# A change to a kernel

A Trainium2 kernel in raw Bass. Each change is traced through the code before it is run; then its result is given, and at the end why.

## The inputs

From the reference program:

~~~python
D_MODEL = 1024
BATCH = 1
SEQ = 128
DEPTH = 1
DEC_BATCH = 1
DEC_SEQ = 1024
PAST_LEN = 128
GRID_W = 64
EPS = 1e-6
NEG_INF = -1e30
N_BRANCH = 3
MIX_W = D_MODEL // 2
M_HEADS = 4
M_DH = MIX_W // M_HEADS
M_CHUNK = 128
C_GROUPS = 4
C_DG = MIX_W // C_GROUPS
C_CHUNK = 128
A_HEADS = 8
A_KV = 2
A_GROUP = A_HEADS // A_KV
A_DH = MIX_W // A_HEADS
A_KVW = A_KV * A_DH
WINDOW = 128
A_BLOCK = 128
ROPE_BASE = 10000.0
ROPE_AXIS = A_DH // 2
ROPE_FREQS = ROPE_AXIS // 2
N_KEYS = 128
N_EXPERTS = N_KEYS * N_KEYS
PEER_HEADS = 8
PEER_DK = 256
PEER_TOPK = 16
PEER_BLOCK = 128
IN_W = 7 * MIX_W + 4 * M_HEADS + 2 * A_KVW
kernel_name = 'hybrid_mlstm_gmlp_swa_peer_diffusion_step'
~~~

The reference program's inputs, by name, type and shape:

~~~text
x_prompt: float32 [1, 128, 1024]
x_sample: float32 [1, 1024, 1024]
cache_k: float32 [1, 1, 128, 2, 64]
cache_v: float32 [1, 1, 128, 2, 64]
state_C: float32 [1, 1, 2, 4, 128, 128]
state_n: float32 [1, 1, 2, 4, 128]
state_m: float32 [1, 1, 2, 4]
c: float32 [1, 1024]
c_ctx: float32 [1024]
w_ada: float32 [1, 1024, 6144]
b_ada: float32 [1, 6144]
g_norm1: float32 [1, 1024]
g_norm2: float32 [1, 1024]
w_in: float32 [1, 1024, 3856]
b_gates_m: float32 [1, 4, 4]
g_mlstm: float32 [1, 4, 128]
w_spatial: float32 [1, 4, 128, 128]
b_spatial: float32 [1, 4, 128]
sink: float32 [1, 8]
w_branch: float32 [1, 3, 512, 1024]
w_merge: float32 [1, 1024, 3072]
b_merge: float32 [1, 3072]
w_out: float32 [1, 1024, 1024]
w_peer_q: float32 [1, 1024, 2048]
peer_keys: float32 [1, 8, 2, 128, 128]
peer_u: float32 [1, 16384, 1024]
peer_v: float32 [1, 16384, 1024]
g_final: float32 [1024]
~~~

## The kernel

This version passes the check below. Parts that the changes do not touch are left out, as marked.

~~~python
from contextlib import ExitStack
import numpy as np
import concourse.bass as bass
from concourse import mybir
F32 = mybir.dt.float32
U32 = mybir.dt.uint32
# ... lines 7 to 12 stand in the diff
LAT = 8
TILES = 1 + LAT
EPS = 1e-6
MIX = D // 2
MH, MD = 4, 128
AH, AKV, AD = 8, 2, 64
IN_W = 7 * MIX + 4 * MH + 2 * AKV * AD
NEXP = 16384
PH, TOPK = 8, 16
PICKS = PH * TOPK
HP = 2 * PH
# ... lines 24 to 28 left out
        self.eng, self.sem, self.base, self.n, self.i, self.per = eng, sem, 0, 0, None, 0
# ... lines 30 to 37 left out
    def link(self, ins):
        ins.then_inc(self.sem, 1)
        self.n += 1
        self.eng.wait_ge(self.sem, self.value())
# ... lines 42 to 45 left out
def group_rows(h):
    kv = h // (AH // AKV)
    return slice(kv * AD, (kv + 1) * AD)
# ... lines 49 to 93 left out
def modulate(nc, T, keep):
    NB = MOD_FIRST
    with nc.cleanup_on_exit(), ExitStack() as ctx:
        sb = lambda n, s, d=F32: ctx.enter_context(nc.sbuf_tensor(n, s, d))
        sem = nc.alloc_semaphore
# ... lines 99 to 109 left out
        def _(sp):
            sp.dma_start(cond[:, 0, :], T["c_ctx"].rearrange("(k p) -> p k", p=P), allow_slow_non_contiguous=True).then_inc(cond_in, 16)
            sp.dma_start(cond[:, 1, :], T["c"][0].rearrange("(k p) -> p k", p=P), allow_slow_non_contiguous=True).then_inc(cond_in, 16)
            sp.dma_start(mod[:], T["b_ada"][:, 0:MOD_FIRST * 512].to_broadcast([2, MOD_FIRST * 512])).then_inc(bias_in, 16)
# ... lines 114 to 144 left out
        def _(dve):
            dve.wait_ge(bias_in, 16)
            with dve.Fori(0, NB // 2) as i:
                for u in range(2):
                    dve.wait_ge(prod, 2 * i + u + 1)
                    at = (2 * i + u) * 512
                    nc.vector.tensor_tensor(cols(mod, at, 512), ps[u][0:2, :], cols(mod, at, 512),
                                            ALU.add).then_inc(mod_done, 1)
def load_norm_rows(sp, T, scale_t, shift_t, gain_t, row, sc_col, sh_col, gain, done):
    sp.dma_start(scale_t, T["mod"][row:row + 1, sc_col * D:(sc_col + 1) * D].to_broadcast([P, D])).then_inc(done, 16)
    sp.dma_start(shift_t, T["mod"][row:row + 1, sh_col * D:(sh_col + 1) * D].to_broadcast([P, D])).then_inc(done, 16)
    sp.dma_start(gain_t, gain.to_broadcast([P, D])).then_inc(done, 16)
def project(nc, T, keep):
    with nc.cleanup_on_exit(), ExitStack() as ctx:
        sb = lambda n, s, d=F32: ctx.enter_context(nc.sbuf_tensor(n, s, d))
        sem = nc.alloc_semaphore
# ... lines 161 to 200 left out
        step = sem("pj_dve_step")
# ... lines 202 to 217 left out
        def _(sp):
# ... lines 219 to 222 left out
            sp.dma_start(gb[:], T["b_gates_m"].rearrange("a g h -> a (g h)").to_broadcast([P, 16])).then_inc(small_in, 16)
# ... lines 224 to 248 left out
        def _(pool):
# ... lines 250 to 259 left out
            for tile_, col in ((scale1, 1), (shift1, 0)):
                pool.dma_start(tile_[:], T["mod"][1:2, col * D:(col + 1) * D].to_broadcast([P, D])).then_inc(rows2_in, 16)
# ... lines 262 to 387 left out
        def _(dve):
# ... lines 389 to 394 left out
            def norm(t):
                dve.wait_ge(ss_done, t + 1)
                nc.vector.tensor_scalar(ss[:, 1:2], ss[:, 0:1], 1.0 / D, EPS, ALU.mult, ALU.add).then_inc(ms_done, 1)
                dve.wait_ge(rstd_done, t + 1)
                s.link(nc.vector.scalar_tensor_tensor(out=h[:], in0=x[:], scalar=ss[:, 2:3], in1=scale1[:], op0=ALU.mult, op1=ALU.mult))
                nc.vector.tensor_tensor(h[:], h[:], shift1[:], ALU.add).then_inc(h_done, 1)
            def tile(t, final=False):
# ... lines 402 to 410 left out
                heads = qka[:, 0:640].rearrange("p (h d) -> p h d", h=10)
                if is_first(t):
                    nc.vector.tensor_copy(paired(qr[:, 0:8, :]), heads[:, 0:8, :].rearrange("p (b a) d -> p b a d", b=2))
                    nc.vector.tensor_copy(qr[:, 8:10, :], heads[:, 8:10, :]).then_inc(qr_done, 1)
                else:
# ... lines 416 to 427 left out
                    nc.vector.tensor_tensor(qr[:, 8:10, :], rot_c[:, 8:10, :], turned_s[:, 8:10, :], ALU.add).then_inc(qr_done, 1)
                dve.wait_ge(ssv_done, t + 1)
                nc.vector.tensor_scalar(ss[:, 4:5], ss[:, 3:4], 1.0 / MIX, EPS, ALU.mult, ALU.add).then_inc(msv_done, 1)
# ... lines 431 to 457 left out
def mlstm(nc, T, keep):
    W = MD + 1
# ... lines 460 to 462 left out
    with nc.cleanup_on_exit(), ExitStack() as ctx:
        sb = lambda n, s, d=F32: ctx.enter_context(nc.sbuf_tensor(n, s, d))
        sem = nc.alloc_semaphore
# ... lines 466 to 523 left out
        step = sem("ml_dve_step")
        block = ctx.enter_context(nc.Block())
        def order(eng, cell, between=None, steps=None):
# ... lines 527 to 542 left out
        def _(sp):
# ... lines 544 to 574 left out
            for q in range(NM):
                sp.dma_start(mod_rows[q], T["b_ada"][:, (MOD_FIRST + q) * 512:(MOD_FIRST + q + 1) * 512].to_broadcast([2, 512])).then_inc(mod_bias_in, 16)
# ... lines 577 to 596 left out
        def _(pool):
# ... lines 598 to 604 left out
            for q in range(NM):
                pool.wait_ge(mod_read, q + 1)
                nc.gpsimd.tensor_tensor(mod_rows[q], mod_raw[:, q % 2, :], mod_rows[q], ALU.add).then_inc(mod_done, 1)
# ... lines 608 to 743 left out
        def _(dve):
# ... lines 745 to 748 left out
            nc.vector.tensor_tensor(log_f[:], log_f[:], tmp[:], ALU.subtract).then_inc(f_done, 1)
# ... lines 750 to 765 left out
            nc.vector.tensor_tensor(g[:], li[:], b[:], ALU.subtract).then_inc(g_done, 1)
# ... lines 767 to 803 left out
            def exponent(s, d, t):
# ... lines 805 to 807 left out
                nc.vector.scalar_tensor_tensor(out=arg[:].rearrange("p (h n) -> p h n", h=MH), in0=ps[0][:].rearrange("p (h n) -> p h n", h=MH),
                                               scalar=-1.0, in1=causal[:, d, :].unsqueeze(1).to_broadcast([P, MH, P]),
                                               op0=ALU.mult, op1=ALU.add).then_inc(arg_done, 1)
            def cell(s, n, d, t, following):
# ... lines 812 to 821 left out
                nc.vector.tensor_tensor(vw[:], v1[d][:], wt[:, :, e:e + 1].to_broadcast([P, MH, W]), ALU.mult).then_inc(vw_done, 1)
# ... lines 823 to 859 left out
def attend(nc, T, keep):
    with nc.cleanup_on_exit(), ExitStack() as ctx:
        sb = lambda n, s, d=F32: ctx.enter_context(nc.sbuf_tensor(n, s, d))
        sem = nc.alloc_semaphore
# ... lines 864 to 892 left out
        step, gain_done = sem("at_dve_step"), sem("at_gain_done")
# ... lines 894 to 902 left out
        def _(sp):
# ... lines 904 to 908 left out
            sp.dma_start(sink, T["sink"].to_broadcast([P, AH])).then_inc(small_in, 16)
# ... lines 910 to 912 left out
            sp.dma_start(gm[:], T["g_mlstm"].rearrange("a h n -> a (h n)").to_broadcast([P, MIX])).then_inc(gm_in, 16)
# ... lines 914 to 928 left out
            for n, c in enumerate((2, 4, 3)):
# ... lines 930 to 952 left out
        def _(pe):
# ... lines 954 to 1000 left out
            for u in range(NH + 1):
# ... lines 1002 to 1007 left out
                for q, (at, kind, n) in enumerate(turns):
# ... lines 1009 to 1011 left out
        def _(act):
# ... lines 1013 to 1028 left out
            for u in range(NH + 1):
# ... lines 1030 to 1038 left out
                for q, (at, kind, n) in enumerate(turns):
# ... lines 1040 to 1045 left out
            for q, (at, kind, n) in enumerate(turns):
# ... lines 1047 to 1049 left out
        def _(dve):
            s_ = Steps(dve, step)
            dve.wait_ge(small_in, 48)
            dve.wait_ge(win_in[0], 16)
            def softmax(u):
# ... lines 1055 to 1060 left out
                s_.link(nc.vector.tensor_tensor(sm[u % 2][:, 0:w], ps_s[u % 3][:, 0:w], mask(u), ALU.add))
                s_.link(nc.vector.tensor_reduce(top[:, at:at + 1], sm[u % 2][:, 0:w], AX_X, ALU.max))
# ... lines 1063 to 1065 left out
            def squares(m):
                s_.link(nc.vector.tensor_tensor(hs[:], hd[:, 0, m * MIX:(m + 1) * MIX], hd[:, 1, m * MIX:(m + 1) * MIX], ALU.add))
                s_.link(nc.vector.tensor_tensor(sq[:], hs[:], hs[:], ALU.mult))
                s_.link(nc.vector.tensor_reduce(ms[:], sq[:].rearrange("p (h n) -> p h n", h=MH), AX_X, ALU.add))
                nc.vector.tensor_scalar(ms[:], ms[:], 1.0 / MD, EPS, ALU.mult, ALU.add).then_inc(ms_done, 1)
            def mixed(m):
                dve.wait_ge(rstd_done, m + 1)
                s_.link(nc.vector.tensor_tensor(hs[:].rearrange("p (h n) -> p h n", h=MH), hs[:].rearrange("p (h n) -> p h n", h=MH),
                                                rstd[:].unsqueeze(2).to_broadcast([P, MH, MD]), ALU.mult))
# ... lines 1075 to 1078 left out
            def differ(t):
                part = slice(t % 2 * AH, t % 2 * AH + AH)
                nc.vector.tensor_tensor(es[:, part], sink, top[:, part], ALU.subtract).then_inc(diff_done, 1)
            def mixed_a(t):
                part = slice(t % 2 * AH, t % 2 * AH + AH)
                dve.wait_ge(es_done, t + 1)
                s_.link(nc.vector.tensor_tensor(rec[:, part], es[:, part], total[:, part], ALU.add))
# ... lines 1086 to 1089 left out
                nc.vector.tensor_tensor(ya.rearrange("p (h n) -> p h n", h=AH), ps_o[:].rearrange("p (h n) -> p h n", h=AH),
                                        rec[:, part].unsqueeze(2).to_broadcast([P, AH, AD]), ALU.mult).then_inc(ya_done, 1)
            for u in range(NH):
# ... lines 1093 to 1096 left out
                if h in (1, 3, 5):
                    squares(GT * t + h // 2)
                if h in (2, 4, 6):
                    mixed(GT * t + h // 2 - 1)
                if h == AH - 1:
# ... lines 1102 to 1108 stand in the diff
        self.hold = sb(f"{name}_hold", [P, 2])
        self.v16 = sb(f"{name}_v16", [P, 2, TOPK])
        self.i16 = sb(f"{name}_i16", [P, 2, TOPK], U32)
        self.i16f = sb(f"{name}_i16f", [P, 2, TOPK])
        self.cand = sb(f"{name}_cand", [P, TOPK, TOPK])
        self.vs = sb(f"{name}_vs", [P, TOPK])
        self.ic = sb(f"{name}_ic", [P, TOPK], U32)
        self.part = sb(f"{name}_part", [P, 2, TOPK], U32)
        self.partf = sb(f"{name}_partf", [P, 2, TOPK])
        self.oh = sb(f"{name}_oh", [P, 2, TOPK, TOPK])
        self.e12 = sb(f"{name}_e12", [P, 2, TOPK])
    def top16(self, link, rows, values, indices):
        nc = self.nc
        carry = lambda: nc.vector.memset(self.hold[:, 0:1], 0.0)
# ... lines 1123 to 1140 left out
        link(last)
    def counted(self, dve, step, number, done):
        count = [number * PICK + done]
        def link(ins):
            ins.then_inc(step, 1)
# ... lines 1146 to 1183 stand in the diff
    s_.link(nc.vector.reciprocal(tot[:], tot[:]))
    s_.link(nc.vector.tensor_tensor(gw, heads, tot[:].unsqueeze(2).to_broadcast([P, PH, TOPK]), ALU.mult))
GROUPS = ((0, 1, 2), (3, 4, 5), (6, 7, 8))
NG, GT = len(GROUPS), len(GROUPS[0])
GN = GT * P
NM, NO, NQ = 3 * DC, DC, HP
W = 5
# ... lines 1191 to 1196 left out
def load_unit(sp, T, keep, s, unit):
    kind, g, j = unit
    slot, into = keep.w_or_v[:, (s % W) * 1536:(s % W + 1) * 1536], keep.unit_in[s % W]
    if kind == "merge":
        blk, br = j // 3, j % 3
        at = br * D + blk * P
        sp.dma_start(slot[:, 0:D].rearrange("p (k n) -> p k n", k=DC),
                     T["w_merge"][0, :, at:at + P].rearrange("(k p) n -> p k n", p=P)).then_inc(into, 16)
        sp.dma_start(slot[:, D:D + MIX].rearrange("p (k n) -> p k n", k=4),
                     T["w_branch"][0, br, :, blk * P:(blk + 1) * P].rearrange("(k p) n -> p k n", p=P)).then_inc(into, 16)
    elif kind == "out":
        b, kp = j // 4, j % 4
        sp.dma_start(slot[:, 0:D].rearrange("p (k n) -> p k n", k=2),
                     T["w_out"][0, 2 * kp * P:(2 * kp + 2) * P, b * 512:(b + 1) * 512].rearrange("(k p) n -> p k n", p=P)).then_inc(into, 16)
    else:
        sp.dma_start(slot[:, 0:D].rearrange("p (k n) -> p k n", k=DC),
                     T["w_peer_q"][0, :, j * P:(j + 1) * P].rearrange("(k p) n -> p k n", p=P)).then_inc(into, 16)
def load_states(sp, T, keep, g, i):
    t, at = GROUPS[g][i], i * 20 * P
# ... lines 1216 to 1218 left out
    at = i * 20 * P + D + MIX
    sp.dma_start(keep.act_or_u[:, at:at + 2 * MIX], T["yt"][GROUPS[g][i]]).then_inc(keep.group_in, 16)
def load_row(sp, T, r, dst, c, into):
    sp.dma_start(dst, T["mod"][r:r + 1, c * D:(c + 1) * D].to_broadcast([P, D])).then_inc(into, 16)
def tail(nc, T, keep):
    GATHER = (0, 5, 6, 7, 8)
    DENSE = (1, 2, 3, 4)
# ... lines 1226 to 1228 left out
    ND = len(DENSE)
    NTOK = ND * P
    NCH = NEXP // P
    GC, OCT, BLK, HB = 4, 8, 16, 4
# ... lines 1233 to 1235 left out
    R = 8
    ROWS = 2 * PICKS
    NROW = len(GATHER) * ROWS
    pick_slot = ([40, 42, 44, 46, 48, 50, 52, 53] + [54, 55, 56, 57, 59, 60, 61, 62] + [63, 65, 66, 67, 68, 69, 70, 71]
                 + [88, 90, 92, 94, 96, 98, 99, 100] + [101, 102, 104, 105, 106, 108, 109, 110] + [113, 114, 115, 116, 117, 118, 128, 130])
    pick_tile = [t for t in (0, 1, 2, 3, 4, 5) for _ in range(PH)]
# ... lines 1242 to 1248 stand in the diff
    RD = R + 2
    NX = (N0 + R) // R * R
    slot_of = [n % R if n < NX else (n - NX) % RD for n in range(NROW)]
    filled = [slot_of[:n + 1].count(slot_of[n]) for n in range(NROW)]
    last_in = [max([m for m in range(max(0, n - RD), n) if slot_of[m] == slot_of[n]], default=-1) for n in range(NROW)]
# ... lines 1254 to 1272 left out
    PICK_GAP = 8
    pick_rows = {ROWS * (gi - 1) + 8 + 26 * j: (gi, j) for gi in range(2, len(GATHER)) for j in range(PH)}
    number_of = lambda gi, j: (ND + gi) * PH + j if gi else j
    def place(s):
        return GROUPS[units[s][1]]
    with nc.cleanup_on_exit(), ExitStack() as ctx:
        sb = lambda n, s, d=F32: ctx.enter_context(nc.sbuf_tensor(n, s, d))
        sem = nc.alloc_semaphore
# ... lines 1281 to 1309 left out
        heads = sb("tl_heads", [P, 4, 2, P])
# ... lines 1311 to 1313 left out
        picker = Picker(nc, sb, "tl_pk", keep.iota[:, 0:TOPK])
        e12 = [merged_or_w[:, 9 * GN + 3 * P:9 * GN + 5 * P].rearrange("p (a n) -> p a n", a=2), keep.spare[:, 0:2 * P].rearrange("p (a n) -> p a n", a=2)]
        exd = [w_or_v[:, W * 1536 + 3 * P:W * 1536 + 4 * P], keep.spare[:, 2 * P:3 * P]]
        gwd = keep.spare[:, 3 * P:4 * P].rearrange("p (h k) -> p h k", k=TOPK)
        minus = [keep.spare[:, (4 + b) * P:(5 + b) * P] for b in range(2)]
        pickt = [a.rearrange("p (a n) -> p a n", a=3) for a in (merged_or_w[:, 9 * GN:9 * GN + 3 * P], w_or_v[:, W * 1536:W * 1536 + 3 * P])]
        tot, gw = sb("tl_tot", [P, PH]), keep.spare2[:, 0:P].rearrange("p (h k) -> p h k", k=TOPK)
# ... lines 1321 to 1323 left out
        hold = sb("tl_hold", [P, 2])
# ... lines 1325 to 1335 left out
            sem(f"tl_{n}") for n in ("h_t", "h_out", "key_t", "key_out", "q_done", "qt_done", "s_done", "sc_done"))
        st_h2t = sem("tl_st_h2t")
        st_x1 = [sem(f"tl_st_x1{b}") for b in range(GT)]
        st_h2 = [sem(f"tl_st_h2{b}") for b in range(2)]
# ... lines 1340 to 1345 stand in the diff
        h2g_in, x1_in, x1d_in, h2t_in, end_in, gate2_in = (
            sem(f"tl_{n}") for n in ("h2g_in", "x1_in", "x1d_in", "h2t_in", "end_in", "gate2_in"))
        exd_in, exd_done, gwd_done, pk_t, pk_out, a_done, b_done, b_half, gm_done, g_out = (
            sem(f"tl_{n}") for n in ("exd_in", "exd_done", "gwd_done", "pk_t", "pk_out", "a_done", "b_done", "b_half", "gm_done", "g_out"))
# ... lines 1350 to 1357 left out
        endms_done, endrstd_done, fin_done, stored, step = (sem(f"tl_{n}") for n in ("endms", "endrstd", "fin", "stored", "step"))
# ... lines 1359 to 1363 left out
        both = lambda a: slice(a % 2 * AH, a % 2 * AH + AH)
        one = lambda u: slice(u // AH % 2 * AH + u % AH, u // AH % 2 * AH + u % AH + 1)
        half_of = lambda gi: ((gi + 1) % 2) * PICKS
        mslot = lambda g, k: 8 if k == 0 and g > 0 else k
        score_of = lambda g, h, i: (g * PH + h) * GT + i
        dense_before = [sum(t in DENSE for q in GROUPS[:g] for t in q) for g in range(NG + 1)]
        @block.sync
        def _(sp):
# ... lines 1372 to 1393 left out
            def load_head(number):
                t, h = pick_tile[number], number % PH
                if number >= 4:
                    sp.wait_ge(picked, number - 3)
                o = score_of(t // GT, h, t % GT)
                sp.wait_ge(st_sc[o % 3], 16 * (o // 3) + 16)
                sp.dma_start(heads[:, number % 4].rearrange("p a n -> p (a n)"), T["sc"][t, h]).then_inc(head_in[number % 4], 16)
# ... lines 1401 to 1408 left out
            def load_g(o, b):
                if o >= 2:
                    sp.wait_ge(w_done, OCT * (o - 1))
                part = slice(16 * b, 16 * b + 16)
# ... lines 1413 to 1415 left out
            sp.dma_start(gain2, T["g_norm2"].to_broadcast([P, D])).then_inc(gain_in, 16)
            sp.dma_start(keep.iota[:], T["const_iota"]).then_inc(iota_in, 16)
            for t in range(GT):
                load_x(t)
            last_merge = {units.index(("merge", g, NM - 1)) + i: (g + 1, i) for g in range(NG - 1) for i in range(GT)}
            for d in range(NU):
# ... lines 1422 to 1451 left out
                if kind == "query" and j == 0:
                    for i, t in enumerate(GROUPS[g]):
                        if t in DENSE:
                            sp.wait_ge(h_out, 2 * t + 2)
                            sp.dma_start(T["h2t"][t].rearrange("p (k n) -> p k n", k=DC), merged[:, 0:DC, i * P:(i + 1) * P]).then_inc(st_h2t, 16)
                for number, slot in enumerate(pick_slot):
                    if slot == d + 2:
                        load_head(number)
# ... lines 1460 to 1466 stand in the diff
                if kind == "query" and g == NG - 1 and j == 4:
                    sp.wait_ge(st_h2t, 16 * ND)
                    for i, t in enumerate(DENSE):
                        sp.dma_start(h2t[:, :, i * P:(i + 1) * P], T["h2t"][t].rearrange("p (k n) -> p k n", k=DC)).then_inc(h2t_in, 16)
# ... lines 1471 to 1484 left out
            for k in range(3):
                sp.wait_ge(st_sc[k], 16 * TILES * PH // 3)
            for b in range(2):
                sp.wait_ge(g_stored[b], 16 * ND * P // BLK // 2)
            sp.wait_ge(s_done, TILES * PH)
            load_g(0, 1)
            load_u(3)
            sp.dma_start(gate2, T["mod"][0:1, 5 * D:6 * D].to_broadcast([P, D])).then_inc(end_in, 16)
            sp.dma_start(gfin, T["g_final"].rearrange("(a d) -> a d", a=1).to_broadcast([P, D])).then_inc(end_in, 16)
            sp.dma_start(acc[:], T["x1"][GATHER[0]]).then_inc(x1_in, 16)
            load_v(2)
            load_v(3)
            loads = {step_of(ROWS * gi + PICKS) + 3: gi + 1 for gi in range(1, len(GATHER) - 1)}
            ends = {step_of(ROWS * (gi + 1)) + 3: gi for gi in range(len(GATHER) - 1)}
            for s in range(NCH):
# ... lines 1500 to 1507 left out
                if s in loads:
                    gi = loads[s]
                    sp.wait_ge(dots_done, gi)
                    sp.dma_start(h2g[:], T["h2"][GATHER[gi]]).then_inc(h2g_in, 16)
                if s in ends:
                    gi = ends[s]
                    sp.wait_ge(fin_done, gi + 1)
                    sp.dma_start(y_of(GATHER[gi]), x1g if gi else acc[:]).then_inc(stored, 16)
                    if gi == 0:
                        sp.dma_start(gate2, T["mod"][1:2, 5 * D:6 * D].to_broadcast([P, D])).then_inc(gate2_in, 16)
                    sp.wait_ge(stored, 16 * gi + 16)
                    sp.dma_start(x1g, T["x1"][GATHER[gi + 1]]).then_inc(x1_in, 16)
            sp.wait_ge(act_done, NCH)
            flat = h2t.rearrange("p k n -> p (k n)")
            for i in range(ND):
                sp.dma_start(flat[:, i * D:(i + 1) * D], T["x1"][DENSE[i]]).then_inc(x1d_in, 16)
            sp.wait_ge(fin_done, len(GATHER))
            sp.dma_start(y_of(GATHER[-1]), x1g).then_inc(stored, 16)
            for i in range(ND):
                sp.wait_ge(fin_done, len(GATHER) + 1 + i)
                sp.dma_start(y_of(DENSE[i]), flat[:, i * D:(i + 1) * D]).then_inc(stored, 16)
            sp.wait_ge(stored, 16 * TILES)
        @block.gpsimd
        def _(pool):
# ... lines 1532 to 1541 left out
            def gather(n):
                gi, k = n // ROWS, n % ROWS
                if gi == 0 and k < PICKS and k % TOPK == 0:
                    pool.wait_ge(picked, k // TOPK + 1)
                if k == 0 and gi > 0:
                    pool.wait_ge(picked, number_of(gi, PH - 1) + 1)
# ... lines 1548 to 1555 left out
                at = half_of(gi) + k
                nc.gpsimd.indirect_dma_start(ring[slot_of[n]], None, table[0], bass.IndirectOffsetOnAxis(
                    ap=keep.ids[:, at:at + 1], axis=0)).then_inc(row_in[slot_of[n]], 16)
            def load_head(number, t, h):
                pool.wait_ge(picked, number - 3)
                pool.dma_start(heads[:, number % 4].rearrange("p a n -> p (a n)"), T["sc"][t, h]).then_inc(late_head_in[number % 4], 16)
            def weigh(s):
                pool.wait_ge(geld_done, s + 1)
# ... lines 1564 to 1571 stand in the diff
                kind, g, j = units[s]
                if kind == "out" and j == NO - 1:
                    for i in range(GT):
                        rsqrt(GT * g + i)
            s = 0
            for n in range(sent, NROW):
                while s < NCH and (step_rows[s - GC] if s >= GC else FIRST_ADD - 6 * (GC - s)) + RD <= n:
                    weigh(s)
                    s += 1
# ... lines 1581 to 1586 stand in the diff
                    load_head(number_of(gi, j), GATHER[gi], j)
            while s < NCH:
                weigh(s)
                s += 1
            for f in range(len(GATHER) - 1, TILES):
                end_rsqrt(f)
        @block.tensor
        def _(pe):
# ... lines 1595 to 1629 left out
            def merge_unit(s, g, j):
# ... lines 1631 to 1643 left out
                if g > 0 and j == 3:
                    pe.wait_ge(sc_done, GT * PH * g)
# ... lines 1646 to 1703 left out
            def query_unit(s, g, j):
# ... lines 1705 to 1717 left out
                if j == NQ - 1:
                    scores(g, PH - 1)
# ... lines 1720 to 1732 left out
            def turn_keys():
                pe.wait_ge(keep.keys_in, 16)
                for b in range(4):
                    for a in range(4):
                        tr = nc.tensor.transpose(ps[:, 4 + b, a * P:(a + 1) * P], keep.keyr[:, 4 * b + a, :], ident[:])
# ... lines 1738 to 1743 stand in the diff
                if c >= 2:
                    pe.wait_ge(g_out, c - 1)
                for a in range(3):
                    src = e12[i % 2][:, a, :] if a < 2 else gwd.rearrange("p h k -> p (h k)")
                    tr = nc.tensor.transpose(ps[:, 6 + c % 2, a * P:(a + 1) * P], src, ident[:])
                tr.then_inc(pk_t, 1)
# ... lines 1750 to 1794 left out
            def values(v):
# ... lines 1796 to 1804 left out
                for c in range(GC):
                    slot = (GC * g + c) % (2 * GC)
                    for b in range(2):
                        mm = nc.tensor.matmul(ps_o[v % 2][:, b, :], w[:, slot, i * P:(i + 1) * P], vch[:, slot, b * 512:(b + 1) * 512],
# ... lines 1809 to 1814 left out
            pe.wait_ge(sc_done, TILES * PH)
# ... lines 1816 to 1826 left out
        def _(act):
            def exponentials(gi):
                at = half_of(gi)
                nc.scalar.activation(keep.ex[:, at:at + PICKS], keep.ex[:, at:at + PICKS], ACT.Exp).then_inc(ex_done, 1)
# ... lines 1831 to 1839 left out
            def turned_h2(t):
                at = slice((t % GT) * P, (t % GT + 1) * P)
# ... lines 1842 to 1844 left out
            def queries(g, j):
# ... lines 1846 to 1849 left out
                if j >= 4:
                    act.wait_ge(s_done, GT * (PH * g + (j - 4) // 2 + 1))
                elif g > 0:
                    act.wait_ge(s_done, GT * PH * g)
# ... lines 1854 to 1856 left out
                if j == NQ - 1:
                    score_rows(g, PH - 1)
            def score_rows(g, h):
                for i, t in enumerate(GROUPS[g]):
# ... lines 1861 to 1871 left out
            def pick_rows_out(i):
                act.wait_ge(pk_t, i + 1)
# ... lines 1874 to 1877 left out
            def hot_cols(n):
# ... lines 1879 to 1884 left out
                for u in range(HB):
                    t = HB * b + u
                    a = nc.scalar.activation(hot[:, n % 2, 1, u, :], keep.iota[:], ACT.Abs, bias=pickt[i % 2][:, 1, t:t + 1], scale=-1.0)
# ... lines 1888 to 1917 left out
            def at_sink(a):
                act.wait_ge(fdiff_done, a + 1)
                nc.scalar.activation(es[:, both(a)], es[:, both(a)], ACT.Exp).then_inc(fes_done, 1)
# ... lines 1921 to 1927 left out
            for s in range(NU + 2):
# ... lines 1929 to 1935 left out
                if s in share_slot:
                    i = share_slot[s]
                    act.wait_ge(exd_in, i + 1)
                    nc.scalar.activation(exd[i % 2][:, 0:PICKS], exd[i % 2][:, 0:PICKS], ACT.Exp).then_inc(exd_done, 1)
                if s == pick_slot[PH - 1] + 2:
# ... lines 1941 to 1975 left out
            gelu_at = {step_of(ROWS * gi + PICKS): gi for gi in range(1, len(GATHER))}
            exp_at = {step_of(ROWS * (gi - 1) + 8 + 26 * (PH - 1)) + 3: gi for gi in range(2, len(GATHER))}
# ... lines 1978 to 1997 left out
        def _(dve):
            s_ = Steps(dve, step)
            def product(g, j):
# ... lines 2001 to 2009 left out
                else:
# ... lines 2011 to 2014 left out
                    nc.vector.tensor_tensor(into, into, gate[:, br, :], ALU.add).then_inc(sum_done, 1)
            def scale_rows():
                s_.link(nc.vector.scalar_tensor_tensor(out=scale2, in0=scale2, scalar=1.0, in1=gain2, op0=ALU.add, op1=ALU.mult))
            def add_mixed(t):
# ... lines 2019 to 2024 left out
                for b in range(2):
                    at, y = slice(b * 512, (b + 1) * 512), ps[:, 2 * i + b, :]
                    dve.wait_ge(o_done, NO * g + 4 * b + 4)
                    s_.link(nc.vector.tensor_tensor(y, y, gate1[:, at], ALU.mult))
                    nc.vector.tensor_tensor(x[:, at], x[:, at], y, ALU.add).then_inc(y_read, 1)
            def mean_square(t):
# ... lines 2031 to 2035 left out
                nc.vector.tensor_scalar(ss[:, i, 1:2], ss[:, i, 0:1], 1.0 / D, EPS, ALU.mult, ALU.add).then_inc(ms_done, 1)
            def modulated(t):
# ... lines 2038 to 2049 left out
                nc.vector.tensor_tensor(into, into, shift2, ALU.add).then_inc(h2_done, 1)
            def dot(n):
# ... lines 2052 to 2054 left out
                if k == 0 and gi == 1:
                    dve.wait_ge(sc_done, TILES * PH)
# ... lines 2057 to 2061 left out
            def add_row(n):
# ... lines 2063 to 2066 left out
                nc.vector.scalar_tensor_tensor(out=into, in0=ring[slot_of[n]], scalar=wts[:, k:k + 1],
                                               in1=into, op0=ALU.mult, op1=ALU.add).then_inc(used, 1)
            def weights_of(gi):
                dve.wait_ge(used, ROWS * gi + PICKS)
                s_.link(nc.vector.memset(ps_row if gi else x1g, 0.0))
                nc.vector.memset(hold[:, 1:2], 0.0).then_inc(dots_done, 1)
                dve.wait_ge(ex_done, gi + 1)
                sum_to_one(nc, s_, keep.ex[:, half_of(gi):half_of(gi) + PICKS], tot, gw)
                dve.wait_ge(gelu_done, gi + 1)
                s_.link(nc.vector.tensor_tensor(wts, gelu, gw.rearrange("p h k -> p (h k)"), ALU.mult))
            def finish(f, made, total, x2):
                s_.link(nc.vector.tensor_tensor(total, made, gate2, ALU.mult))
                s_.link(nc.vector.tensor_tensor(x2, total, x2, ALU.add))
                s_.link(nc.vector.scalar_tensor_tensor(out=total, in0=x2, scalar=1.0, in1=x2, op0=ALU.mult, op1=ALU.mult,
                                                       accum_out=ss[:, 0, 0:1]))
# ... lines 2082 to 2113 stand in the diff
                dve.wait_ge(exd_done, i + 1)
                if i >= 1:
                    dve.wait_ge(pk_t, i)
                heads_ = exd[i % 2][:, 0:PICKS].rearrange("p (h k) -> p h k", k=TOPK)
                s_.link(nc.vector.tensor_reduce(tot[:], heads_, AX_X, ALU.add))
                s_.link(nc.vector.reciprocal(tot[:], tot[:]))
                nc.vector.tensor_tensor(gwd, heads_, tot[:].unsqueeze(2).to_broadcast([P, PH, TOPK]), ALU.mult).then_inc(gwd_done, 1)
            def hot_rows(n):
# ... lines 2122 to 2125 left out
                if n >= NCOL:
                    for u in range(HB):
                        t = HB * b + u
                        nc.vector.tensor_scalar(hot[:, n % 2, 1, u, :], keep.iota[:], pickt[i % 2][:, 1, t:t + 1], pickt[i % 2][:, 2, t:t + 1],
                                                ALU.is_equal, ALU.mult)
                first = pickt[i % 2][:, 0, HB * b:HB * (b + 1)]
                nc.vector.tensor_tensor(hot[:, n % 2, 0], keep.iota[:].unsqueeze(1).to_broadcast([P, HB, P]),
                                        first.unsqueeze(2).to_broadcast([P, HB, P]), ALU.is_equal).then_inc(a_done, 1)
            def add_dense(v):
# ... lines 2135 to 2142 left out
                else:
                    dve.wait_ge(add_done, v - GC + 1)
                    nc.vector.tensor_tensor(dacc[:, i, :], dacc[:, i, :], made, ALU.add).then_inc(add_done, 1)
            def at_softmax(u):
# ... lines 2147 to 2152 left out
                s_.link(nc.vector.tensor_tensor(keep.sm[u % 2], ps[:, 4 + u % 2, :], win_of(u // AH), ALU.add))
                s_.link(nc.vector.tensor_reduce(top[:, one(u)], keep.sm[u % 2], AX_X, ALU.max))
# ... lines 2155 to 2157 left out
            def at_differ(a):
                nc.vector.tensor_tensor(es[:, both(a)], sink, top[:, both(a)], ALU.subtract).then_inc(fdiff_done, 1)
            def at_mixed(a):
                dve.wait_ge(fes_done, a + 1)
                s_.link(nc.vector.tensor_tensor(rec[:, both(a)], es[:, both(a)], total[:, both(a)], ALU.add))
                s_.link(nc.vector.reciprocal(rec[:, both(a)], rec[:, both(a)]))
# ... lines 2164 to 2166 left out
                nc.vector.tensor_tensor(keep.ya.rearrange("p (h n) -> p h n", h=AH), ps[:, 7, :].rearrange("p (h n) -> p h n", h=AH),
                                        rec[:, both(a)].unsqueeze(2).to_broadcast([P, AH, AD]), ALU.mult).then_inc(fya_done, 1)
            dve.wait_ge(iota_in, 16)
            for s in range(NU):
# ... lines 2171 to 2180 left out
                for number, slot in enumerate(pick_slot):
                    if slot == s:
                        t, h = pick_tile[number], number % PH
                        if t in DENSE:
                            pick_dense(number, DENSE.index(t), h, hots)
                        else:
                            pick_gather(number, GATHER.index(t), h, hots)
# ... lines 2188 to 2215 left out
            for n in range(N0, NROW):
                gi, k = n // ROWS, n % ROWS
                if k < PICKS:
                    dot(n)
                else:
# ... lines 2221 to 2235 stand in the diff
                    weights_of(gi)
                if k == ROWS - 1:
                    dve.wait_ge(used, n + 1)
                    dve.wait_ge(x1_in, 16 * gi + 16)
                    if gi == 0:
# ... lines 2241 to 2255 left out
            for i in range(ND):
                finish(len(GATHER) + i, dacc[:, i, :], dacc[:, i, :], h2t.rearrange("p k n -> p (k n)")[:, i * D:(i + 1) * D])
SCRATCH = {"mod": [2, 6 * D], "ht": [TILES, P, D], "kv": [TILES, P, 2 * MIX], "og": [TILES, P, MIX],
           "qat": [TILES, P, 4 * P], "qkt": [TILES, P, 2 * MIX], "yct": [TILES, P, MIX],
           "yt": [TILES, P, 2 * MIX], "h2t": [TILES, P, D], "x1": [TILES, P, D], "h2": [TILES, P, D],
           "sc": [TILES, PH, P, 2 * P], "g": [32, P, 16 * P]}
# ... lines 2262 to 2266 left out
    keep.kat = late[:, 0:(TILES + 1) * P]
    keep.va = late[:, (TILES + 1) * P:FREE].rearrange("p (t n) -> p t n", t=TILES + 1)
    keep.ckt = late[:, FREE:FREE + P]
    keep.cv = late[:, FREE + 2 * P:FREE + 3 * P]
    keep.win_mid, keep.win_end = (late[:, FREE + a * P:FREE + (a + 4) * P] for a in (3, 7))
    keep.qat = [late[:, FREE + a * P:FREE + (a + 4) * P] for a in (11, 19)]
    keep.sm, keep.pr, keep.pt = ([late[:, FREE + (b + 4 * u) * P:FREE + (b + 4 * u + 4) * P] for u in range(2)] for b in (27, 35, 43))
    keep.ya, keep.yat = (late[:, FREE + a * P:FREE + (a + 4) * P] for a in (51, 55))
    small = FREE + 59 * P
    keep.sink = late[:, small:small + AH]
    keep.top, keep.ntop, keep.total, keep.es, keep.rec = (late[:, small + AH + 2 * a * AH:small + AH + (2 * a + 2) * AH] for a in range(5))
def trunk(nc, ins, outs, phases=99, debug=False):
# ... lines 2279 to 2281 left out
    keep = Keep()
    with nc.cleanup_on_exit(), ExitStack() as ctx:
        keep.w_in = [nc.alloc_semaphore(f"w_in{k}") for k in range(DC)]
        keep.ident = ctx.enter_context(nc.sbuf_tensor("ident", [P, P], F32))
        keep.iota = ctx.enter_context(nc.sbuf_tensor("iota", [P, P], F32))
        keep.ids = ctx.enter_context(nc.sbuf_tensor("ids", [P, 2 * PICKS], U32))
        keep.ex = ctx.enter_context(nc.sbuf_tensor("ex", [P, 2 * PICKS], F32))
        with ExitStack() as weights:
# ... lines 2290 to 2292 left out
            with ExitStack() as mixer:
# ... lines 2294 to 2308 left out
                keep.unit_in = [nc.alloc_semaphore(f"unit_in{k}") for k in range(W)]
# ... lines 2310 to 2333 left out
~~~

## The check

Each version is built for the chip and then run in the instruction-level simulator with its race detector on. The run must end, and the outputs must be finite and agree with the reference within bounds. A version can fail by a data race, a semaphore race, a deadlock, NaN or inf, wrong values, a read of memory that it has not written, or a refusal by the build. The simulator fills memory that was never written with NaN and refuses most reads of bytes that still belong to an earlier tile.

## Change 1, to the kernel above

~~~diff
--- before.py
+++ after.py
@@ -7,6 +7,7 @@
 ALU = mybir.AluOpType
 ACT = mybir.ActivationFunctionType
 AX_X = mybir.AxisListType.X
+AX_XY = mybir.AxisListType.XY
 P = 128
 D = 1024
 DC = D // P
@@ -1102,7 +1103,8 @@
                     differ(t)
             mixed_a(GT - 1)
 TOP16 = 5
-PICK = 2 * TOP16 + 6
+PICK = 2 * TOP16 + 3
+PLACE = 5
 class Picker:
     def __init__(self, nc, sb, name, iota):
         self.nc, self.iota = nc, iota
@@ -1146,38 +1148,48 @@
             count[0] += 1
             dve.wait_ge(step, count[0])
         return link
-    def halves_of(self, dve, step, number, halves):
+    def halves_of(self, dve, step, picked, number, halves, scaled):
         nc, link = self.nc, self.counted(dve, step, number, 0)
         nc.vector.memset(self.hold[:, 0:1], 0.0)
         self.top16(link, halves, [self.v16[:, a, :] for a in range(2)], [self.i16[:, a, :] for a in range(2)])
-        nc.vector.tensor_copy(self.i16f[:], self.i16[:])
+        dve.wait_ge(picked, number)
+        if scaled:
+            nc.vector.tensor_scalar(self.i16f[:, 0, :], self.i16[:, 0, :], float(P), None, ALU.mult)
+            nc.vector.tensor_copy(self.i16f[:, 1, :], self.i16[:, 1, :])
+        else:
+            nc.vector.tensor_copy(self.i16f[:], self.i16[:])
         square = [P, TOPK, TOPK]
         link(nc.vector.tensor_tensor(self.cand[:], self.v16[:, 0, :].unsqueeze(2).to_broadcast(square),
                                      self.v16[:, 1, :].unsqueeze(1).to_broadcast(square), ALU.add))
-    def best_of(self, dve, step, number, shifted):
+    def best_of(self, dve, step, parted, number, shifted):
         nc, link = self.nc, self.counted(dve, step, number, TOP16 + 1)
         nc.vector.memset(self.hold[:, 0:1], 0.0)
         self.top16(link, [self.cand[:].rearrange("p a b -> p (a b)")], [self.vs[:]], [self.ic[:]])
-        nc.vector.tensor_tensor(shifted, self.vs[:], self.vs[:, 0:1].to_broadcast([P, TOPK]), ALU.subtract)
-    def places_of(self, dve, step, number, ids, picked, keep_e12=None):
-        nc, link = self.nc, self.counted(dve, step, number, 2 * TOP16 + 1)
         nc.vector.tensor_scalar(self.part[:, 0, :], self.ic[:], 4, None, ALU.logical_shift_right)
         link(nc.vector.tensor_scalar(self.part[:, 1, :], self.ic[:], TOPK - 1, None, ALU.bitwise_and))
         link(nc.vector.tensor_copy(self.partf[:], self.part[:]))
         both = [P, 2, TOPK, TOPK]
-        link(nc.vector.tensor_tensor(self.oh[:], self.partf[:].unsqueeze(3).to_broadcast(both),
-                                     self.iota.unsqueeze(1).unsqueeze(1).to_broadcast(both), ALU.is_equal))
-        link(nc.vector.tensor_tensor(self.oh[:], self.oh[:], self.i16f[:].unsqueeze(2).to_broadcast(both), ALU.mult))
+        nc.vector.tensor_tensor(self.oh[:], self.partf[:].unsqueeze(3).to_broadcast(both),
+                                self.iota.unsqueeze(1).unsqueeze(1).to_broadcast(both), ALU.is_equal).then_inc(parted, 1)
+        nc.vector.tensor_tensor(shifted, self.vs[:], self.vs[:, 0:1].to_broadcast([P, TOPK]), ALU.subtract)
+    def places_of(self, pool, step, parted, number, ids, picked, keep_e12=None):
+        nc = self.nc
+        both = [P, 2, TOPK, TOPK]
+        pool.wait_ge(parted, number + 1)
+        nc.gpsimd.tensor_tensor(self.oh[:], self.oh[:], self.i16f[:].unsqueeze(2).to_broadcast(both), ALU.mult).then_inc(step, 1)
+        pool.wait_ge(step, PLACE * number + 1)
+        for n, w in enumerate((8, 4, 2)):
+            nc.gpsimd.tensor_tensor(self.oh[:, :, :, 0:w], self.oh[:, :, :, 0:w], self.oh[:, :, :, w:2 * w], ALU.add).then_inc(step, 1)
+            pool.wait_ge(step, PLACE * number + 2 + n)
+        pair = [self.oh[:, :, :, w:w + 1] for w in range(2)]
         if keep_e12 is not None:
-            link(nc.vector.tensor_reduce(keep_e12, self.oh[:], AX_X, ALU.add))
-            nc.vector.memset(self.hold[:, 0:1], 0.0).then_inc(picked, 1)
-            dve.wait_ge(picked, number + 1)
-            return
-        link(nc.vector.tensor_reduce(self.e12[:], self.oh[:], AX_X, ALU.add))
-        nc.vector.scalar_tensor_tensor(out=ids, in0=self.e12[:, 0, :], scalar=float(P), in1=self.e12[:, 1, :],
-                                       op0=ALU.mult, op1=ALU.add).then_inc(picked, 1)
-        dve.wait_ge(picked, number + 1)
-        nc.vector.memset(self.hold[:, 1:2], 0.0)
+            nc.gpsimd.tensor_tensor(keep_e12.unsqueeze(3), pair[0], pair[1], ALU.add).then_inc(step, 1)
+            pool.wait_ge(step, PLACE * number + 5)
+            nc.gpsimd.memset(self.hold[:, 1:2], 0.0).then_inc(picked, 1)
+        else:
+            nc.gpsimd.tensor_tensor(self.e12[:].unsqueeze(3), pair[0], pair[1], ALU.add).then_inc(step, 1)
+            pool.wait_ge(step, PLACE * number + 5)
+            nc.gpsimd.tensor_tensor(ids, self.e12[:, 0, :], self.e12[:, 1, :], ALU.add).then_inc(picked, 1)
 def sum_to_one(nc, s_, ex, tot, gw):
     heads = ex.rearrange("p (h k) -> p h k", k=TOPK)
     s_.link(nc.vector.tensor_reduce(tot[:], heads, AX_X, ALU.add))
@@ -1242,7 +1254,7 @@
     share_slot = {64: 0, 73: 1, 103: 2, 112: 3}
     dots_in = {**{s: 4 for s in range(72, 78)}, 78: 2, 79: 2, 81: 3, 82: 5, 83: 4, 84: 4, 85: 4, 86: 6, 87: 6, 88: 3,
                **{s: 3 for s in range(89, 98, 2)}, 90: 5, 92: 6, 94: 6, 96: 6, 97: 4, 98: 4, 103: 5, 107: 5, 111: 6, 112: 6,
-               **{s: 5 for s in range(120, 124)}, **{s: 4 for s in range(124, 128)}, 128: 2, 129: 6, 130: 2,
+               **{s: 4 for s in range(120, 124)}, **{s: 3 for s in range(124, 127)}, 128: 2, 129: 6, 130: 2,
                **{s: 4 + s % 2 for s in range(131, 144)}}
     dots_before = [sum(c for s, c in dots_in.items() if s < slot) for slot in range(NU + 1)]
     N0 = dots_before[NU]
@@ -1340,6 +1352,7 @@
         st_sc = [sem(f"tl_st_sc{k}") for k in range(3)]
         head_in = [sem(f"tl_head_in{b}") for b in range(4)]
         late_head_in = [sem(f"tl_late_head_in{b}") for b in range(4)]
+        parted, place_step = sem("tl_parted"), sem("tl_place_step")
         picked, pick_step, used, dots_done, gelu_done, ex_in, ex_done = (
             sem(f"tl_{n}") for n in ("picked", "pick_step", "used", "dots_done", "gelu_done", "ex_in", "ex_done"))
         row_in = [sem(f"tl_row_in{k}") for k in range(RD)]
@@ -1460,7 +1473,7 @@
                 if d == 66:
                     sp.wait_ge(st_h2[0], 16)
                     sp.dma_start(h2g[:], T["h2"][GATHER[0]]).then_inc(h2g_in, 16)
-                if d == 124:
+                if d == 131:
                     sp.wait_ge(dots_done, 1)
                     sp.wait_ge(st_h2[GATHER[1] % 2], 16 * (GATHER[1] // 2 + 1))
                     sp.dma_start(h2g[:], T["h2"][GATHER[1]]).then_inc(h2g_in, 16)
@@ -1564,8 +1577,20 @@
                 pool.wait_ge(gp_in[(s // OCT) % 2], 32 * (s // (2 * OCT)) + 32)
                 into = w[:, s % (2 * GC), :].rearrange("p (b t) -> p b t", t=BLK)
                 nc.gpsimd.tensor_tensor(into, into, gp[:, (s // OCT) % 2, :, s % OCT, :], ALU.mult).then_inc(w_done, 1)
+            def places(number, t, h):
+                if t in DENSE:
+                    i, at = DENSE.index(t), slice(h * TOPK, (h + 1) * TOPK)
+                    if h == 0 and i >= 2:
+                        pool.wait_ge(pk_t, i - 1)
+                    picker.places_of(pool, place_step, parted, number, None, picked, e12[i % 2][:, :, at])
+                else:
+                    at = half_of(GATHER.index(t)) + h * TOPK
+                    picker.places_of(pool, place_step, parted, number, keep.ids[:, at:at + TOPK], picked)
             sent = 0
             for s in range(NU):
+                for number, slot in enumerate(pick_slot):
+                    if slot == s:
+                        places(number, pick_tile[number], number % PH)
                 while s > pick_slot[0] and sent < dots_before[s + 1] + R:
                     gather(sent)
                     sent += 1
@@ -1581,6 +1606,10 @@
                 if n % ROWS == RD and n >= ROWS:
                     end_rsqrt(n // ROWS - 1)
                 gather(n)
+                behind = n - RD - 3 - PICK_GAP
+                if behind in pick_rows:
+                    gi, j = pick_rows[behind]
+                    places(number_of(gi, j), GATHER[gi], j)
                 ahead = n - RD - 4 + 12
                 if ahead in pick_rows:
                     gi, j = pick_rows[ahead]
@@ -1738,6 +1767,7 @@
                     tr.then_inc(key_t, 1)
             def turn_picks(i):
                 pe.wait_ge(gwd_done, i + 1)
+                pe.wait_ge(picked, PH * (pick_tile.index(DENSE[i]) // PH + 1))
                 c = turn_at[i]
                 if i == 0:
                     pe.wait_ge(fy_out, NLATE)
@@ -2082,32 +2112,31 @@
                 nc.vector.tensor_scalar(ss[:, 0, 1:2], ss[:, 0, 0:1], 1.0 / D, EPS, ALU.mult, ALU.add).then_inc(endms_done, 1)
                 dve.wait_ge(endrstd_done, f + 1)
                 nc.vector.scalar_tensor_tensor(out=x2, in0=x2, scalar=ss[:, 0, 2:3], in1=gfin, op0=ALU.mult, op1=ALU.mult).then_inc(fin_done, 1)
-            def first_pick(number):
+            def first_pick(number, scaled):
                 b = number % 4
                 first = len(pick_slot)
                 if number < first:
                     dve.wait_ge(head_in[b], 16 * (number // 4) + 16)
                 else:
                     dve.wait_ge(late_head_in[b], 16 * ((number - first) // 4) + 16)
-                picker.halves_of(dve, pick_step, number, [heads[:, b, a, :] for a in range(2)])
-            def pick(number, shifted, between, ids=None, keep_e12=None):
-                first_pick(number)
+                picker.halves_of(dve, pick_step, picked, number, [heads[:, b, a, :] for a in range(2)], scaled)
+            def pick(number, shifted, between, scaled):
+                first_pick(number, scaled)
                 if between:
                     hot_rows(between[0])
-                picker.best_of(dve, pick_step, number, shifted)
+                picker.best_of(dve, pick_step, parted, number, shifted)
                 for n in between[1:]:
                     hot_rows(n)
-                picker.places_of(dve, pick_step, number, ids, picked, keep_e12)
             def pick_dense(number, i, h, between):
                 at = slice(h * TOPK, (h + 1) * TOPK)
                 if h == 0 and i >= 2:
                     dve.wait_ge(pk_t, i - 1)
-                pick(number, exd[i % 2][:, at], between, keep_e12=e12[i % 2][:, :, at])
+                pick(number, exd[i % 2][:, at], between, False)
                 if h == PH - 1:
                     nc.vector.memset(hold[:, 0:1], 0.0).then_inc(exd_in, 1)
             def pick_gather(number, gi, h, between):
                 at = slice(half_of(gi) + h * TOPK, half_of(gi) + (h + 1) * TOPK)
-                pick(number, keep.ex[:, at], between, ids=keep.ids[:, at])
+                pick(number, keep.ex[:, at], between, True)
                 if h == PH - 1:
                     nc.vector.memset(hold[:, 0:1], 0.0).then_inc(ex_in, 1)
             def share(i):
@@ -2221,15 +2250,11 @@
                     add_row(n)
                 if n in pick_rows:
                     gj, h = pick_rows[n]
-                    first_pick(number_of(gj, h))
+                    first_pick(number_of(gj, h), True)
                 if n - PICK_GAP in pick_rows:
                     gj, h = pick_rows[n - PICK_GAP]
                     at = half_of(gj) + h * TOPK
-                    picker.best_of(dve, pick_step, number_of(gj, h), keep.ex[:, at:at + TOPK])
-                if n - 2 * PICK_GAP in pick_rows:
-                    gj, h = pick_rows[n - 2 * PICK_GAP]
-                    at = half_of(gj) + h * TOPK
-                    picker.places_of(dve, pick_step, number_of(gj, h), keep.ids[:, at:at + TOPK], picked)
+                    picker.best_of(dve, pick_step, parted, number_of(gj, h), keep.ex[:, at:at + TOPK])
                     if h == PH - 1:
                         nc.vector.memset(hold[:, 0:1], 0.0).then_inc(ex_in, 1)
                 if k == PICKS - 1:
~~~

### Trace

1. The diff, hunk by hunk.
- `AX_XY` is a new name; no printed line uses it.
- `PICK` goes from 16 to 13, and `PLACE = 5` is new.
- `halves_of` gains `dve.wait_ge(picked, number)` and, for gather tiles, scales `i16f[:,0,:]` by 128.
- `best_of` takes over `part`, `partf` and the one-hot `oh`, and increments `parted`.
- `places_of` moves to Pool: a multiply, halvings 8/4/2, a last add, and `picked`.
- `dots_in` loses rows at slots 120 to 127.
- `parted` and `tl_place_step` are new semaphores.
- The SP load of `h2g` moves from d 124 to d 131.
- Pool gets `places`, called in the unit loop and, through `behind`, in the row loop.
- PE `turn_picks` waits on `picked`.
- The DVE callers lose `places_of`; `ex_in` now follows `best_of`.

2. Step counts on DVE. `halves_of` links 5 times in `top16` and once for `cand`: 6. `best_of` starts at `TOP16 + 1` = 6, adds 5, then `part` and `partf`: 13. That equals `PICK`, so number 1 starts at 13 and number 71 at 923. The unlinked `oh` and `shifted` do not touch `pick_step`.

3. Step counts on Pool. Per number: multiply 1, halvings 2, 3, 4, last add 5. The waits are `PLACE * number + 1`, `+2`, `+3`, `+4`, `+5`, with number 0 ending at 5 and number 71 at 360. Every read of a Pool result follows a wait on its own increment, which is what the Trainium skill's GPSIMD page asks for, since consecutive Pool instructions are no barrier between cores.

4. Arithmetic and operands. Sixteen products fold to 8, 4, 2, and `pair` adds columns 0 and 1. For gather, 128·i is at most 16256, so the fp32 sum is exact and is written to U32 `ids`, as the removed DVE line did. Dense e12 stays unscaled (`scaled` False), matching the later one-hot compare. All operands are SBUF; slices `[P,2,16,w]` have three free dims like the old DVE multiply. `keep_e12.unsqueeze(3)` matches `[P,2,16,1]`.

5. Can DVE overwrite `i16f` or `oh` while Pool reads them? Number n waits `picked >= n` before writing `i16f`, and `oh` comes later. Are `picked` counts in number order? The numbers are 0–7 for tile 0, dense 8–39, tile 5 40–47, then 48–71, and Pool calls `places` in that order. In the other direction, `parted` fires on the `oh` compare, behind the `i16f` writes and the linked `cand` on the strict-FIFO DVE. Ordered both ways.

6. `hold`: Pool writes column 1, DVE column 0; disjoint. Successive Pool memsets are chained through `picked`, DVE, and `parted`.

7. `e12` reaching PE. The old path implied it through `exd_in`. PE now waits `PH * (pick_tile.index(DENSE[i]) // PH + 1)`: 16, 24, 32, 40, exactly the last head of each tile. Buffer reuse for i = 2 and 3: `pool.wait_ge(pk_t, i - 1)` means transposes 0 and 1 respectively have read it.

8. `ids`. gi 2 reuses the half of gi 0. Its first `places` call comes after gather 285 (264 + 21) and waits for `parted` from the DVE pick at row 272. DVE has by then consumed rows up to 272, so gathers up to 255, with their index reads, are finished. gi 3 reuses the half of gi 1 with the same distance (528 against 511). Gather 512 waits `picked >= 56`; number 55 is placed after gather 467, earlier on that queue.

9. Does Pool waiting on its own `picked` hang? Unit loop: `places(0)` stands before the first gather at slot 41. Gather 16 needs number 1, slot 42. Gather 256 needs number 47 at slot 130, yet the unit loop only sends N0 + 8 rows.

10. N0 by hand: 128 at slot 112; +16 = 144 after 123; +9 = 153 after 126; 128 to 130 give 163; 131 to 143 add 59, giving 222. So `sent` ends at 230 and NX = 230 // 8 · 8 = 224. Gathers 224–229 take slots 0–5, whose last users 216–221 lie inside `last_in`'s range. Slots 8 and 9 start at 232 and 233, in the late loop. Their storage and guards, with `step_of` and `step_rows`, are left out; nothing printed contradicts them.

11. Late loop cycles. `first_pick` at key K waits for number−1, placed after gather K−26+21 = K−5, and DVE needs gather K anyway. Pool at gather K+21 needs `best_of` from row K+8; gather K+21 already waited for row K+11 used. `load_head` at gather K+2 needs number−4, placed far earlier.

12. The unit loop's delicate spot is Pool's `rsqrt` at slot 127, the last "out" unit if units run group by group. No pick sits at 127, and gathers there reach row 160, enough for DVE slots 128 and 129 (2 + 6). Pick 46 at slot 128 needs number 45, placed at 118. Pick 47 at slot 130 needs number 46, which Pool places only after those three `rsqrt` calls, so DVE must give its `ms_done` values before pick 47. That DVE dispatch is left out. The dots of slot 130 need the same passage through Pool, so the requirement there is only slightly earlier. No cycle is shown. Slot 79's `rsqrt` has the nearest picks at 71 and 88, and number 24 needs only number 23.

13. SP: `load_head` waits `picked >= number - 3`. Number 47 at d 128 needs 43, placed at slot 116. The `h2g` load at d 131 waits `dots_done` 1, whose row 127 falls at slot 112; its reader is row 256, after the unit loop.

14. `ex_in` and `exd_in`: `shifted` is followed on the same FIFO queue by the incrementing memset, so its data precede Exp. The removed `dve.wait_ge(picked, number + 1)` protected no remaining DVE read: DVE no longer touches `e12` or `ids`.

15. Weighing: no printed line fails. The riskiest new access is Pool's read of `oh` and `i16f`, closed by `parted` and `dve.wait_ge(picked, number)`. The remaining risk is a hang around slots 127 to 130, resting on left-out lines. A pass is forecast.

Verdict before the run: it passes the check (chance of passing: 77 in 100).

### Result

The version was refused by the build.

~~~text
AssertionError: tensor_tensor on nc.gpsimd: an integer add needs in0, in1 and out of one dtype, got dt.float32, dt.float32 and dt.uint32 (neuron-cc: NCC_EBIR028 "Integer TensorTensor operation add requires matching dtypes for all operands"); convert first, or use nc.vector.tensor_tensor
  line 1543, in tail: @block.gpsimd
  line 1593, in _: places(number, pick_tile[number], number % PH)
  line 1588, in places: picker.places_of(pool, place_step, parted, number, keep.ids[:, at:at + TOPK], picked)
  line 1192, in places_of: nc.gpsimd.tensor_tensor(ids, self.e12[:, 0, :], self.e12[:, 1, :], ALU.add).then_inc(picked, 1)
~~~

## Trying a fix

The build refuses a Pool `tensor_tensor` add whose in0 and in1 are float32 and whose out is uint32. The line is the last of `places_of`: both rows of `e12` are F32 and `ids` is a slice of `keep.ids`, declared U32. The change moved this sum from a DVE `scalar_tensor_tensor`, which had passed, to a Pool add. The repair has to sum in F32 and convert afterwards, on Pool. The copy reads the sum, so a sixth step and wait must stand between them. `PLACE` serves every number, gather or dense, so it becomes 6 and the dense branch must also give six increments: number 0 ends at 6, number 71 at 432. The other printed Pool adds and the multiply in `places_of` use F32 throughout.

~~~diff
--- before.py
+++ after.py
@@ -1105,5 +1105,5 @@
 TOP16 = 5
 PICK = 2 * TOP16 + 3
-PLACE = 5
+PLACE = 6
 class Picker:
     def __init__(self, nc, sb, name, iota):
@@ -1186,9 +1186,13 @@
             nc.gpsimd.tensor_tensor(keep_e12.unsqueeze(3), pair[0], pair[1], ALU.add).then_inc(step, 1)
             pool.wait_ge(step, PLACE * number + 5)
+            nc.gpsimd.memset(self.hold[:, 1:2], 0.0).then_inc(step, 1)
+            pool.wait_ge(step, PLACE * number + 6)
             nc.gpsimd.memset(self.hold[:, 1:2], 0.0).then_inc(picked, 1)
         else:
             nc.gpsimd.tensor_tensor(self.e12[:].unsqueeze(3), pair[0], pair[1], ALU.add).then_inc(step, 1)
             pool.wait_ge(step, PLACE * number + 5)
-            nc.gpsimd.tensor_tensor(ids, self.e12[:, 0, :], self.e12[:, 1, :], ALU.add).then_inc(picked, 1)
+            nc.gpsimd.tensor_tensor(self.e12[:, 0, :], self.e12[:, 0, :], self.e12[:, 1, :], ALU.add).then_inc(step, 1)
+            pool.wait_ge(step, PLACE * number + 6)
+            nc.gpsimd.tensor_copy(ids, self.e12[:, 0, :]).then_inc(picked, 1)
 def sum_to_one(nc, s_, ex, tot, gw):
     heads = ex.rearrange("p (h k) -> p h k", k=TOPK)
~~~

The add is now F32 throughout, and the copy converts whole numbers of at most 16383, exact in fp32. Both branches give six step increments, each waited for, and `picked` still follows the last access. No storage is added. The build stopped in the Pool block, before the DVE block was reached, so a second fault may be hidden: a hang around slots 127 to 130, or earlier users of the dense `e12` memory, whose guards are left out. A pass is still likelier. Chance of passing: 69 in 100.

The patched version passed the check.

The run confirms that F32 sums with a conversion behind them build, and that six steps per number in both branches end with right values. The patch cures the fault and keeps the move to Pool. It gives up one more Pool instruction and wait per number; on the dense branch that memset only keeps the count equal. The message also offers `nc.vector.tensor_tensor`, so the conversion on Pool was not the only possible repair. No run tested the hunks one by one, and the patched version was not run on a chip.

## Why change 1 failed

The deciding rule comes from the message: a Pool `tensor_tensor` add with a 32-bit integer output, here uint32, needs both inputs and the output in one dtype. It fits the Trainium skill's GPSIMD page, which describes the exact integer add for operands all of one 32-bit integer dtype. Before the change the sum was a `scalar_tensor_tensor` on DVE, another instruction on another engine, which the rule did not reach.

On a chip. The build refuses this version, so no program exists and nothing reaches a chip.

The trace in hindsight. Step 4 went wrong. It says the sum "is written to U32 `ids`, as the removed DVE line did", and checks only that 128·i plus an index is exact in fp32. It assumed that Pool's `tensor_tensor` converts its output as the Vector instruction did. The removed line reads `nc.vector.scalar_tensor_tensor(out=ids, ...)`; the new one reads `nc.gpsimd.tensor_tensor(ids, ...)`. Step 4 even names the U32 output, then treats the operands as legal from memory space and shape alone. Step 15's "no printed line fails" is false for the same reason. Step 3 also overstates the page it cites, though this decided nothing: the page asks for the wait where a Pool instruction reads partitions that a different core wrote, and the operands of these instructions all start at partition 0, so each core reads what it wrote itself.

The counts recount correctly: `PICK` 13, `PLACE` 5 ending at 360, N0 222, NX 224. Steps 12 and 15 put the remaining risk on a hang around slots 127 to 130. The patched version leaves that schedule as it was apart from one more Pool step per number, and its run ended, so no hang showed.

To carry over. When an operation moves from the Vector engine to Pool, compare the dtypes of both inputs and the output of every `tensor_tensor` add that then runs there, also where it was another instruction before. An add of two F32 inputs into a U32 output, as here, is refused on Pool: either convert in a separate instruction, as the repair does with `tensor_copy`, or use `nc.vector.tensor_tensor`, as the message offers.
